# A change to a kernel

A Trainium2 kernel in raw Bass. Each change is traced through the code before it is run; then its result is given, and at the end why.

## The inputs

From the reference program:

~~~python
D_MODEL = 1024
BATCH = 1
SEQ = 256
DEPTH = 1
N_META = 16
BLOCK = 128
PAD_FRONT = BLOCK - N_META
N_HEADS = 8
QK_NOPE = 64
QK_ROPE = 32
V_DIM = 64
Q_LORA = 256
KV_LORA = 128
ROPE_THETA = 10000.0
ATTN_SCALE = (QK_NOPE + QK_ROPE) ** -0.5
ATTN_WIDTH = N_HEADS * V_DIM
CONV_DIM = 512
CONV_GROUPS = 8
CONV_W = 3
MIX_WIDTH = ATTN_WIDTH + CONV_DIM
IN_COLS = Q_LORA + KV_LORA + QK_ROPE + 3 * CONV_DIM
SPLITS = [Q_LORA, Q_LORA + KV_LORA, Q_LORA + KV_LORA + QK_ROPE,
          Q_LORA + KV_LORA + QK_ROPE + CONV_DIM, Q_LORA + KV_LORA + QK_ROPE + 2 * CONV_DIM]
N_GROUPS = 4
EXPERTS_PER_GROUP = 8
N_EXPERTS = N_GROUPS * EXPERTS_PER_GROUP
TOP_K = 2
D_FF = 256
EPS = 1e-6
NEG_INF = -1e30
LRU_WIDTH = D_MODEL
LRU_BLOCKS = 16
LRU_BLOCK_W = LRU_WIDTH // LRU_BLOCKS
LRU_C = 8.0
CONV_W_2 = 4
ATT_HEADS = 16
ATT_HEAD_DIM = 64
ATT_WIDTH = ATT_HEADS * ATT_HEAD_DIM
Q_BLOCK = 128
D_FF_2 = 4 * D_MODEL
PLE_DIM = 256
NORM_EPS = 1e-6
IN_WIDTH = sum(IN_SPLITS)
def setup_inputs(seed=0):
    out = dict(first_inputs(seed))
    for name, value in second_inputs(seed + 1).items():
        if name != "x":
            out[name + "_2"] = value
    return out
def setup_inputs(seed=0):
    import zlib
    import numpy as np
    out = dict(_drawn_inputs(seed))
    spreads = {}
    factors = {'b_group_router': 4.257,
     'b_expert_router': 2.755,
     'norm_mix_g_2': 7.537,
     'conv_b_2': 3.743,
     'b_rgate_2': 31.076,
     'b_igate_2': 23.48,
     'norm_mlp_g_2': 16.132,
     'norm_ple_g_2': 200.0,
     'norm_final_g_2': 22.251,
     'p_2': 8.426,
     'w_ple_gate_2': 18.304,
     'w_ple_2': 8.485}
    for name, (base, spread) in spreads.items():
        noise = np.random.default_rng([zlib.crc32(name.encode()), seed]).standard_normal(out[name].shape)
        drawn = base * np.exp(spread * noise) if base else spread * noise
        out[name] = __import__('jax').numpy.asarray(drawn.astype(out[name].dtype))
    for name, factor in factors.items():
        out[name] = (out[name] * factor).astype(out[name].dtype)
    return out
~~~

## The kernel

This version passes the check below. Parts that the changes do not touch are left out, as marked.

~~~python
import math
from contextlib import ExitStack
import numpy as np
import concourse.bass as bass
from concourse import mybir
F32 = mybir.dt.float32
F32R = mybir.dt.float32r
BF16 = mybir.dt.bfloat16
I32 = mybir.dt.int32
U32 = mybir.dt.uint32
ALU = mybir.AluOpType
ACT = mybir.ActivationFunctionType
AX = mybir.AxisListType
P = 128
D = 1024
DC = D // P
S = 256
META = 16
T = S + META
TT = S // P
EPS = 1e-6
HEADS, NOPE, ROPE, VD = 8, 64, 32, 64
QD = NOPE + ROPE
Q_LORA, KV_LORA, CONV = 256, 128, 512
ATTN = HEADS * VD
# ... lines 26 to 38 left out
SLAB = 2048
RING = 12
RING2 = 8
NB = 4
# ... lines 43 to 51 left out
FIRST1 = {name: min(u for u, (i, _, _) in enumerate(UNITS1) if i == s) for s, (name, _) in enumerate(SLABS1)}
WOVEN = FIRST1["xin0"]
# ... lines 54 to 69 left out
U_V, U_GLRU, U_GATT, U_BRL, U_BRA, U_OUT, U_P, U_MLP, U_PLE = 32, 40, 48, 56, 64, 72, 80, 82, 146
# ... lines 71 to 74 left out
def offsets(table):
    at, out = 0, {}
# ... lines 77 to 83 left out
SQ_AT, _ = offsets(NORMS)
NORM_NO = {name: i for i, (name, _) in enumerate(NORMS)}
NCH = dict(NORMS)
SPLITS = [("cq", 2), ("ckv", 1), ("shared", 2), ("y_lru", 8), ("p2", 2), ("y_att", 8)]
SP_AT, _ = offsets(SPLITS)
NSP = dict(SPLITS)
IN_PLACE = ("y_lru", "y_att")
VALUE_AT, _ = offsets([(name, 0 if name in IN_PLACE else n) for name, n in SPLITS])
def build(nc, A, out):
    ctx = ExitStack()
    with ctx:
# ... lines 95 to 106 left out
        def mark(name):
            engine = next(e for e, names in MARKS.items() if name in names)
            return ev(f"{engine}_mark"), MARKS[engine].index(name) + 1
# ... lines 110 to 115 left out
        def ev(name):
            if name not in made:
                made[name] = ctx.enter_context(nc.semaphore(name))
            return made[name]
# ... lines 120 to 125 left out
        HH = sb("HH", [P, 2, S], F32R)
        HL = sb("HL", [P, 2, S], F32R)
# ... lines 128 to 131 left out
        cos_t = sb("cos_t", [P, T])
        sin_t = sb("sin_t", [P, T])
        ident = sb("ident", [P, P])
        ones = sb("ones", [P, P])
        before = sb("before", [P, P])
        swap = sb("swap", [QD, QD])
# ... lines 138 to 154 left out
        warm = sb("warm", [1, 5])
        small_lru = sb("small_lru", [P, 5 * DC])
        overflow = sb("overflow", [1, 1], I32)
        ps = ctx.enter_context(nc.psum_tensor("ps", [P, 8, 512], F32))
# ... lines 159 to 168 left out
        kpe = ar(0, T)
        cq = ar(272, 2 * T).rearrange("p (c t) -> p c t", c=2)
# ... lines 171 to 173 left out
        vtok = hT[:].rearrange("p c t -> p (c t)")[:, 0:3 * ATTN].rearrange("p (k n) -> p k n", k=3)
        qcat = ar(3200, HEADS * S).rearrange("p (h t) -> p h t", h=HEADS)
        kcat = ar(5248, HEADS * T).rearrange("p (h t) -> p h t", h=HEADS)
        prob = ar(7424, 2 * T).rearrange("p (b t) -> p b t", b=2)
        def probT(b):
            t = (ar(7968, 3 * P), XT[:].rearrange("p b t -> p (b t)")[:, 0:3 * P])[b]
            return t.rearrange("p (k t) -> p k t", k=3)
        rope_a = ar(272, 2 * S)
        sq1 = lambda k: ar(2176 + T * k, T)
        mix_sq = lambda k: (ar(S * k, S) if k < 4 else (std, rstd, cos_t, sin_t)[k - 4][:, 0:S])
        mixed_scaled = lambda t: (ar(0, D), ar(7424, D))[t]
        mix_std, mix_root = stat[:, 24:28], stat[:, 28:32]
# ... lines 186 to 190 left out
        h1 = ar(2048, TT * D).rearrange("p (k d) -> p k d", k=TT)
# ... lines 192 to 211 left out
        def att_buf(i):
            g = (0, 4, 7)[i // 4]
            at = Z0 + g * SLAB + (i % 4) * 512
# ... lines 215 to 219 left out
        def cum(b):
            at = Z0 + 6 * SLAB + b * 2 * (S + 1)
            return big[:, at:at + 2 * (S + 1)].rearrange("p (h k) -> p h k", h=2)
        def att(b):
            at = (Z0 + 6 * SLAB + 4 * (S + 1), Z0 + 7 * SLAB + 512)[b]
            return big[:, at:at + 2 * S].rearrange("p (h k) -> p h k", h=2)
        def p_tok(t):
            at = Z0 + 7 * SLAB + 1536 + t * 256
            return big[:, at:at + 256]
# ... lines 229 to 234 left out
        mix_hi = [sel_part(0), sel_part(1), xh2[:, 6, :], xh2[:, 7, :], HH[:, 0, :], HH[:, 1, :], xh2[:, 2, :], xh2[:, 3, :]]
        mix_lo = [sel_part(2), sel_part(3), xl2[:, 6, :], xl2[:, 7, :], HL[:, 0, :], HL[:, 1, :], xl2[:, 2, :], xl2[:, 3, :]]
        mix_in = lambda k: yc[:, k, :] if k < 4 else ps[:, (k - 4) // 2, (k % 2) * S:(k % 2 + 1) * S]
        mix_gain = lambda k: g1("conv_out_norm", k) if k < 4 else g1("attn_out_norm", k - 4)
        def in_mix(k):
            return (0, 4, 5, 1, 2, 3, 6, 7).index(k) + 1
        by_row = lambda a: a.rearrange("p (c q) -> p q c", c=DC)
        in_order = lambda a: a.rearrange("p (q c) -> p q c", c=DC)
# ... lines 243 to 248 stand in the diff
            if name == "kv":
                v = s[:, 0:8 * 160].rearrange("p (c n) -> p c n", c=DC)
                o = buf.rearrange("p (c n) -> p c n", c=DC)
                if j == 0:
                    return v[:, :, 0:P], o
                rep = v[:, :, P:P + ROPE].unsqueeze(2).to_broadcast([P, DC, 4, ROPE])
                return rep, buf.rearrange("p (c r n) -> p c r n", c=DC, r=4)
            if name == "uq":
                v = s[:, 0:2 * 768].rearrange("p (c n) -> p c n", c=2)
                return v[:, :, j * QD:(j + 1) * QD], buf[:, 0:2 * QD].rearrange("p (c n) -> p c n", c=2)
            if name == "ukv":
                v = s[:, 0:D].rearrange("p (h two n) -> p two h n", h=HEADS, two=2)
                return v, buf.rearrange("p (two h n) -> p two h n", h=HEADS, two=2)
# ... lines 262 to 284 left out
        def taken1(u_no):
            names = [UNITS1[k][1] for k in range(u_no + 1) if UNITS1[k][1] not in UNCOUNTED]
            mine = names[-1] in BY_VECTOR
            n = sum((x in BY_VECTOR) == mine for x in names)
            return ev("unit_taken_by_vector" if mine else "unit_taken_by_scalar"), n
# ... lines 290 to 318 left out
        def expert_slabs(queue, parity):
            for q in range(QUADS):
                for s in range(parity, RING, 2):
                    if q == 0:
                        last = max(i for i in range(N1) if (i + SHIFT1) % RING == s)
                        queue.wait_ge(ev("unit_split"), LAST1[last] + 1)
# ... lines 325 to 496 left out
        def _(act):
            s = nc.scalar
            act.dma_start(pos_int[0:1, :], A["positions"]).then_inc(ev("pos_loaded"), 16)
            def high1(u_no):
                if u_no >= U1:
                    return
                if u_no >= NB:
                    act.wait_ge(ev("unit_used"), u_no - NB + 1)
                act.wait_ge(*slab1(UNITS1[u_no][0]))
                src, dst = pack1(u_no, WH[:, u_no % NB, :])
                s.activation(dst, src, ACT.Copy).then_inc(ev("unit_high"), 1)
            def high2(v):
                if v >= U2:
                    return
                act.wait_ge(ev("unit_used"), U1 + v - NB + 1)
                act.wait_ge(*slab2(UNITS2[v][0]))
                src, dst = pack2(v, WH[:, v % NB, :])
                s.activation(dst, src, ACT.Copy).then_inc(ev("unit_high"), 1)
            def take1(u_no, dst, func=ACT.Copy, rows=P, n=T, scale=1.0):
                act.wait_ge(ev("unit_used"), u_no + 1)
                s.activation(dst, ps[0:rows, bank1(u_no), 0:n], func, scale=scale).then_inc(ev("unit_taken_by_scalar"), 1)
# ... lines 518 to 521 left out
            def root_of_mean(name, n):
# ... lines 523 to 525 left out
                s.activation(std[:, 0:n], ps[:, 7, 0:n], ACT.Sqrt, scale=1.0 / (NCH[name] * P), bias=EPS)\
                    .then_inc(ev("std_ready"), 1)
            def high_in_place(src, c, units):
                act.wait_ge(ev("unit_used"), U1 + units)
                s.activation(xh2[:, c, :], src[:, c, :], ACT.Copy).then_inc(ev("split_high"), 1)
            def highs(name, dsts, n, wait=None):
                if wait:
                    act.wait_ge(*wait)
                for c, dst in enumerate(dsts):
                    k = SP_AT[name] + c
                    act.wait_ge(ev("split_value"), VALUE_AT[name] + c + 1)
                    s.activation(dst, XT[:, k % 2, 0:n], ACT.Copy).then_inc(ev("split_high"), 1)
            act.wait_ge(*const("ones"))
            square_root_ahead(0)
            for t in range(TT):
# ... lines 541 to 543 left out
                s.activation(xs(1, t), xs(0, t), ACT.Sqrt, scale=1.0 / D, bias=EPS).then_inc(ev("x_std"), 1)
                if t == 0:
                    act.wait_ge(*mark("meta_square"))
# ... lines 547 to 554 left out
            for k in range(1, NB - 1):
                high1(k)
            for k, dst in enumerate((cq[:, 0, :], cq[:, 1, :], ckv, kpe)):
                high1(k + 3)
                if k < 3:
                    act.wait_ge(ev("unit_used"), k + 1)
                    if k < 2:
                        square("cq", k, ps[:, bank1(k), META:T], S)
# ... lines 563 to 565 left out
                if k == 2:
                    root_of_mean("cq", S)
            highs("cq", [HH[:, c, :] for c in range(2)], S)
            def rope_table(j):
                act.wait_ge(ev("angle_reduced"), j + 1)
                s.activation((sin_t, cos_t)[j][NOPE:QD, :], (ang_k, ang)[j][NOPE:QD, :], ACT.Sin)\
                    .then_inc(ev("rope_table"), 1)
            for k in range(4):
                high1(k + 7)
                take1(FIRST1["gc0"] + k, u[:, k, :])
                if k == 0:
                    root_of_mean("ckv", T)
# ... lines 578 to 604 stand in the diff
                    act.wait_ge(ev("prob_turned"), n - 1)
                s.activation(prob[:, b, 0:keys], ps[:, 4 + b, 0:keys], ACT.Exp, scale=-1.0,
                             bias=small[:, 6 + b:7 + b], accum_out=small[:, 8 + b:9 + b]).then_inc(ev("exp_done"), 1)
            def mix_high(k):
                if k < 4:
                    act.wait_ge(ev("unit_taken_by_vector"), 4 + k + 1)
                    if k >= 2:
                        act.wait_ge(ev("unit_used"), WOVEN + 8)
                else:
# ... lines 614 to 626 stand in the diff
                s.activation(probT(b)[0:META, 2, :], ps[0:META, 6 + b, 3 * P:4 * P], ACT.Copy)\
                    .then_inc(ev("probT_ready"), 1)
                if n + 2 < HEADS * TT:
                    exps(n + 2)
                if n % 2 == 0:
                    high1(WOVEN + 3 + n // 2)
                if n in (9, 11, 13, 15):
                    mix_high((n - 9) // 2)
                if n == 10:
                    mix_high(4)
                    mix_high(5)
            high1(WOVEN + 11)
            mix_high(6)
            mix_high(7)
            square_root_ahead(3)
            u0 = FIRST1["or0"]
# ... lines 643 to 656 stand in the diff
                act.wait_ge(ev("mixed"), t + 1)
                s.activation(junk, h1[:, t, :], ACT.Square, accum_out=st(0, t)).then_inc(ev("tok_square"), 1)
                act.wait_ge(ev("tok_square"), t + 1)
                s.activation(st(1, t), st(0, t), ACT.Sqrt, scale=1.0 / D, bias=EPS).then_inc(ev("tok_std"), 1)
                if t == 0:
                    for k in range(3):
                        high1(u0 + 4 + k)
            for t in range(TT):
                act.wait_ge(ev("h_mixed"), t + 1)
                s.activation(junk, h1[:, t, :], ACT.Square, accum_out=st(3, t)).then_inc(ev("tok_square"), 1)
                act.wait_ge(ev("tok_square"), 1 * TT + t + 1)
                s.activation(st(4, t), st(3, t), ACT.Sqrt, scale=1.0 / D, bias=EPS).then_inc(ev("tok_std"), 1)
            of_chunk = lambda c: ps[:, 4 + c % 4, (c // 4) * S:(c // 4 + 1) * S]
            act.wait_ge(ev("unit_used"), FIRST1["or1"] + 2)
# ... lines 671 to 675 left out
            for c in range(DC):
                turned(0, c)
                s.activation(xh2[:, c, :], of_chunk(c), ACT.Copy, scale=g1("pre_ffn_norm", c))\
                    .then_inc(ev("turned_high"), 1)
            act.wait_ge(*mark("ffn_in_root"))
# ... lines 681 to 683 left out
            u0 = FIRST1["shg"]
            high1(u0 + 3)
            high1(u0 + 4)
            act.wait_ge(ev("unit_used"), u0 + 2)
            for t in range(TT):
                s.activation(sact[:, t, :], ps[:, 1 + t, 0:FF], ACT.Silu, scale=st(5, t)).then_inc(ev("sh_gate"), 1)
            high1(u0 + 5)
            def gathered(n, o, c, bank):
                act.wait_ge(ev("gathered"), n + 1)
                for k in range(2):
                    s.activation(xg[:, o % 2, c + k, :], ps[:, bank, k * 2 * SLOTS:(k + 1) * 2 * SLOTS], ACT.Copy,
                                 scale=gain_pc[:, c + k:c + k + 1]).then_inc(ev("xg_by_scalar"), 1)
            act.wait_ge(ev("gain_pc_loaded"), 16)
            def gathered_first(half):
                act.wait_ge(ev("gathered"), 2 * half + 1)
                for c in range(4):
                    s.activation(xg[:, 0, c, half * SLOTS:(half + 1) * SLOTS],
                                 ps[:, (5, 7)[half], c * SLOTS:(c + 1) * SLOTS], ACT.Copy,
                                 scale=gain_pc[:, c:c + 1]).then_inc(ev("xg_by_scalar"), 1)
            gathered_first(0)
            gathered_first(1)
            act.wait_ge(*mark("group_centred"))
            s.activation(r_ge, r_g4, ACT.Exp).then_inc(ev("scalar_mark"), 1)
            act.wait_ge(*mark("pair_diff"))
            s.activation(r_s(5), r_s(4), ACT.Exp).then_inc(ev("scalar_mark"), 1)
# ... lines 709 to 711 left out
            def rows_of(q):
# ... lines 713 to 715 left out
                s.activation(yrow[:, 0:512], ps[:, 2, :], ACT.Copy).then_inc(ev("rows_by_scalar"), 1)
# ... lines 717 to 725 left out
            for q in range(1, QUADS):
# ... lines 727 to 733 left out
                if q == 4:
                    act.wait_ge(*mark("lambda_abs"))
# ... lines 736 to 808 left out
            def sigmoids(n):
                keys = (n % TT + 1) * P
# ... lines 811 to 828 left out
            for n in range(HEADS2):
# ... lines 830 to 833 left out
                keys = (n % TT + 1) * P
# ... lines 835 to 857 left out
            def turned_rows(no, t):
                for k in range(2):
                    act.wait_ge(ev("rows_turned"), 4 * no + 2 * t + k + 1)
                    bank = (4 if no == 0 else 0) + 2 * t + k
# ... lines 862 to 915 left out
        def _(dve):
            v = nc.vector
            steps = [0]
            def chain(ins):
                steps[0] += 1
                ins.then_inc(ev("vector_step"), 1)
                dve.wait_ge(ev("vector_step"), steps[0])
            def low1(u_no):
                if u_no >= U1:
                    return
                dve.wait_ge(ev("unit_high"), u_no + 1)
                src, h = pack1(u_no, WH[:, u_no % NB, :])
                _, dst = pack1(u_no, WL[:, u_no % NB, :])
                v.tensor_tensor(dst, src, h.bitcast(F32), ALU.subtract).then_inc(ev("unit_split"), 1)
# ... lines 930 to 935 left out
                v.tensor_tensor(dst, src, h.bitcast(F32), ALU.subtract).then_inc(ev("unit_split"), 1)
# ... lines 937 to 956 left out
            def low_in_place(name, src, c):
                dve.wait_ge(ev("split_high"), SP_AT[name] + c + 1)
# ... lines 959 to 967 left out
            v.tensor_tensor_reduce(meta_junk[0:META, :], x_tok[0:META, 2, :], x_tok[0:META, 2, :], 1.0, 0.0, ALU.mult,
                                   ALU.add, xs(0, 2)[0:META, :]).then_inc(ev("vector_mark"), 1)
            dve.wait_ge(ev("pos_loaded"), 16)
            v.tensor_scalar(pos_row[0:1, META:T], pos_int[0:1, :], float(META), None, ALU.add)\
                .then_inc(ev("vector_mark"), 1)
# ... lines 973 to 975 left out
            dve.wait_ge(*mark("meta_std"))
# ... lines 977 to 997 left out
            rows = slice(NOPE, QD)
            angp = ps[rows, 6, 0:T]
            kr_a = rope_a[rows, 0:T]
            def reduce_angle(k):
# ... lines 1002 to 1008 left out
                for part in (p2, p3):
                    chain(v.scalar_tensor_tensor(out=dst[rows, :], in0=tmp, scalar=-part, in1=dst[rows, :],
                                                 op0=ALU.mult, op1=ALU.add))
                chain(v.tensor_scalar(dst[rows, :], dst[rows, :], turn * two_pi, lim, ALU.add, ALU.min))
                v.tensor_scalar(dst[rows, :], dst[rows, :], -lim, None, ALU.max).then_inc(ev("angle_reduced"), 1)
            for k in range(1, 5):
                low1(k)
            dve.wait_ge(*mark("angles"))
            reduce_angle(0)
            low1(5)
            reduce_angle(1)
            low1(6)
            root("cq", S)
            split("cq", scaled([cq[:, c, META:T] for c in range(2)], [g1("q_norm", c) for c in range(2)], S),
                  ch(HL, 0, 2), S, ch(HH, 0, 2))
            low1(7)
            root("ckv", T)
            split("ckv", scaled([ckv], [g1("kv_norm")], T), [KL[:, 0:T]], T, [KH[:, 0:T]])
            for k in range(8, 11):
                low1(k)
            dve.wait_ge(ev("vrows_turned"), 2)
            v.tensor_copy(vec2[:], ps[:, 4, 0:NV2]).then_inc(ev("vecs_ready"), 1)
            dve.wait_ge(*mark("router_high"))
            v.tensor_tensor(router_lo, w_router, router_hi.bitcast(F32), ALU.subtract)\
                .then_inc(ev("vector_mark"), 1)
# ... lines 1034 to 1046 stand in the diff
                    dve.wait_ge(ev("q_roped"), j)
                dve.wait_ge(ev("q_swapped"), j + 1)
# ... lines 1049 to 1055 stand in the diff
            def take_woven(i):
                un = WOVEN + i
                dve.wait_ge(ev("unit_used"), un + 1)
                if i < 4:
                    v.tensor_tensor(u[:, i, :], ps[:, bank1(un), 0:T], u[:, i, :], ALU.mult)\
                        .then_inc(ev("unit_taken_by_vector"), 1)
                    dve.wait_ge(ev("unit_taken_by_vector"), i + 1)
                    w = lambda tap: g1("conv_w", 4 * tap + i)
                    chain(v.tensor_scalar(yc[:, i, :], u[:, i, META:T], w(2), None, ALU.mult))
                    for back in (1, 2):
                        chain(v.scalar_tensor_tensor(out=yc[:, i, :], in0=u[:, i, META - back:T - back],
                                                     scalar=w(2 - back), in1=yc[:, i, :], op0=ALU.mult, op1=ALU.add))
                else:
                    v.tensor_tensor(yc[:, i - 4, :], ps[:, bank1(un), META:T], yc[:, i - 4, :], ALU.mult)\
                        .then_inc(ev("unit_taken_by_vector"), 1)
            def mix_low(k):
                dve.wait_ge(ev("mix_high"), in_mix(k))
                if k < 4:
                    dve.wait_ge(ev("unit_taken_by_vector"), 4 + k + 1)
                else:
                    dve.wait_ge(ev("mix_square"), in_mix(k | 1))
# ... lines 1077 to 1086 stand in the diff
                if n == 0:
                    dve.wait_ge(*const("masks"))
                if n >= 2:
                    dve.wait_ge(ev("exp_done"), n - 1)
# ... lines 1091 to 1117 stand in the diff
                    mix_low(4)
                    mix_low(5)
            mix_low(3)
            low1(WOVEN + 11)
            mix_low(6)
            mix_low(7)
            u0 = FIRST1["or0"]
            low1(u0)
            low1(u0 + 1)
            dve.wait_ge(*mark("mix_std"))
            v.reciprocal(mix_root, mix_std).then_inc(ev("vector_mark"), 1)
            low1(u0 + 2)
            low1(u0 + 3)
            dve.wait_ge(ev("gain_mix_loaded"), 16)
            dve.wait_ge(ev("h_loaded"), 16 * TT)
            dve.wait_ge(*mark("mix_root"))
            for t in range(TT):
                dve.wait_ge(*((ev("mix_summed"), 2) if t == 0 else (ev("unit_used"), u0 + 4)))
                dve.wait_ge(ev("conv_kept"), t + 1)
                h_t = h1[:, t, :].rearrange("p (b n) -> p b n", b=2)
                v.scalar_tensor_tensor(out=h_t, in0=ps[:, 2 * t:2 * t + 2, :], scalar=mix_root[:, 2 + t:3 + t], in1=h_t,
                                       op0=ALU.mult, op1=ALU.add).then_inc(ev("mixed"), 1)
# ... lines 1140 to 1143 left out
                v.scalar_tensor_tensor(out=h1[:, t, :], in0=mixed_scaled(t), scalar=st(2, t), in1=h_tok[:, t, :],
                                       op0=ALU.mult, op1=ALU.add).then_inc(ev("h_mixed"), 1)
                low1(u0 + 4 + t)
            dve.wait_ge(ev("tok_std"), 2 * TT)
            v.reciprocal(st(5), st(4)).then_inc(ev("vector_mark"), 1)
# ... lines 1149 to 1154 left out
            u0 = FIRST1["shg"]
# ... lines 1156 to 1159 left out
            dve.wait_ge(*mark("routed"))
            dve.wait_ge(*const("rank_or"))
            dve.wait_ge(ev("router_loaded"), 64)
            dve.wait_ge(*mark("ffn_in_root"))
# ... lines 1164 to 1174 left out
            v.tensor_tensor(r_g4, glog, bc(r_s(0), GROUPS), ALU.subtract).then_inc(ev("vector_mark"), 1)
# ... lines 1176 to 1195 left out
            v.tensor_tensor(r_m, r_oh1, r_oh2, ALU.add).then_inc(ev("vector_mark"), 1)
            v.tensor_tensor(r_s(4), top8[:, :, 1], top8[:, :, 0], ALU.subtract).then_inc(ev("vector_mark"), 1)
# ... lines 1198 to 1226 left out
            v.tensor_scalar(overflow[:], r_s(8)[0:1, 0:1], CAP + 0.5, None, ALU.is_gt).then_inc(ev("vector_mark"), 1)
# ... lines 1228 to 1280 left out
                v.tensor_tensor(sc(1), lam, sc(0), ALU.min).then_inc(ev("vector_mark"), 1)
# ... lines 1282 to 1415 left out
            def mask(n):
                keys = (n % TT + 1) * P
# ... lines 1418 to 1425 left out
            for n in range(HEADS2):
                j, qt = divmod(n, TT)
                keys = (qt + 1) * P
# ... lines 1429 to 1464 left out
            def low_rows(no, t):
                for k in range(2):
                    dve.wait_ge(ev("rows_high"), 4 * no + 2 * t + k + 1)
                    bank = (4 if no == 0 else 0) + 2 * t + k
# ... lines 1469 to 1488 left out
            def add_and_scale(t, n, value, gain, done):
                part = slice(n * 512, (n + 1) * 512)
# ... lines 1491 to 1555 left out
        def _(pe):
            mm = nc.tensor.matmul
# ... lines 1558 to 1561 left out
            def columns(b, bank, hi, lo, n, step=P, chunks=DC, arrived=None, arriving=DC, event="split_low"):
                for c in range(chunks):
                    if arrived is not None and c < arriving:
                        pe.wait_ge(ev(event), arrived + c + 1)
# ... lines 1566 to 1569 left out
            def unit1(u_no, hi, lo, n, arrived=None, **k):
                pe.wait_ge(ev("unit_split"), u_no + 1)
                if u_no >= 4:
                    pe.wait_ge(*taken1(u_no - 4))
                columns(u_no % NB, bank1(u_no), hi, lo, n, arrived=arrived, **k).then_inc(ev("unit_used"), 1)
            def woven_unit(u_no, c0, c1):
                if c0 == 0:
                    pe.wait_ge(ev("unit_split"), u_no + 1)
                    if u_no >= WOVEN + 2:
                        pe.wait_ge(ev("unit_taken_by_vector"), u_no - WOVEN - 1)
                b = u_no % NB
                for c in range(c0, c1):
                    w = slice(c * P, (c + 1) * P)
                    last = triple(ps[:, bank1(u_no), 0:T], WH[:, b, w], WL[:, b, w], xh1[:, c, :], xl1[:, c, :], c == 0,
                                  c == DC - 1)
                if c1 == DC:
                    last.then_inc(ev("unit_used"), 1)
            def norm(name, n):
                if NORM_NO[name]:
                    pe.wait_ge(ev("std_ready"), NORM_NO[name])
# ... lines 1590 to 1596 left out
            first = lambda c: tr(ps[:, c, META:META + P], x_tok[:, 0, c * P:(c + 1) * P], ident[:])
# ... lines 1598 to 1605 left out
            for c in range(DC):
                tr(ps[:, c, 0:META], x_tok[0:META, 2, c * P:(c + 1) * P], ident[0:META, 0:META])
            pe.wait_ge(ev("x_normed"), 3)
            for c in range(DC):
                tr(ps[:, c, META + P:T], x_tok[:, 1, c * P:(c + 1) * P], ident[:]).then_inc(ev("x_turned"), 1)
            pe.wait_ge(*const("ones"))
            pe.wait_ge(*const("swap"))
            for k in range(8):
                unit1(k, xh1, xl1, T, arrived=0 if k < 2 else None, event="x_low")
                if k == 0:
                    pe.wait_ge(*const("meta_pos"))
                    pe.wait_ge(*mark("pos_ready"))
                    mm(ps[0:QD, 6, 0:T], inv_row[0:1, 0:QD], pos_row[0:1, :], start=True, stop=True)\
                        .then_inc(ev("tensor_mark"), 1)
                if k == 2:
                    norm("cq", S)
                if k == 3:
                    pe.wait_ge(ev("vec2_loaded"), 16 * len(VEC2))
                    tr(ps[:, 4, 0:NV2], vrow2[0:NV2, :], ident[0:NV2, 0:NV2]).then_inc(ev("vrows_turned"), 1)
                if k == 4:
                    norm("ckv", T)
                if k == 5:
# ... lines 1628 to 1665 stand in the diff
                mm(ps[:, k, :], KH[:, tk], WH[:, b, w], start=True, stop=False)
# ... lines 1667 to 1740 stand in the diff
            def triple_rows(o, h, l, b, n, first, last, skip=False):
                w = slice(n * 512, (n + 1) * 512)
# ... lines 1743 to 1766 stand in the diff
                    mm(ps[:, bank, 0:width], flat[:, 0:P], flat[:, 0:width], start=True, stop=True)
            def turn_rows(x, no):
                for t in range(TT):
                    if no == 0 and t == 1:
                        keep_busy(18, 1)
                    pe.wait_ge(ev("tok_normed" if no else "h_mixed"), t + 1)
                    for k in range(4):
# ... lines 1774 to 1779 left out
            turn_rows(h1, 0)
            pe.wait_ge(*mark("router_low"))
            nr = GROUPS + EXPERTS
            for c in range(DC):
# ... lines 1784 to 1786 left out
                for t in range(TT):
                    tk = slice(t * P, (t + 1) * P)
                    mm(ps[:, 3 * t, 0:2 * nr], xh2[:, c, tk], router[:, c, :], start=c == 0, stop=False,
                       skip_group_check=True)
                    last = mm(ps[:, 3 * t, 0:nr], xl2[:, c, tk], router_hi[:, c, :], start=False, stop=c == DC - 1,
                              skip_group_check=True)
            last.then_inc(ev("tensor_mark"), 1)
            u0 = FIRST1["shg"]
            def shared_unit(k, c0=0, c1=4):
                pe.wait_ge(ev("unit_split"), u0 + k + 1)
                up, j = divmod(k, 2)
                b = (u0 + k) % NB
                for c in range(4 * j + c0, 4 * j + c1):
                    w = slice((c % 4) * FF, (c % 4 + 1) * FF)
                    for t in range(TT):
                        tk = slice(t * P, (t + 1) * P)
# ... lines 1803 to 1810 left out
            pe.wait_ge(*mark("chosen_ready"))
# ... lines 1812 to 1814 left out
            mm(o(1), before[:], r_m[:, 1, :], start=False, stop=True).then_inc(ev("tensor_mark"), 1)
            mm(o(2), ones[:], r_m[:, 0, :], start=True, stop=False)
            mm(o(2), ones[:], r_m[:, 1, :], start=False, stop=True).then_inc(ev("tensor_mark"), 1)
# ... lines 1818 to 1903 left out
            for k in range(2):
                un = u0 + 4 + k
                pe.wait_ge(ev("unit_split"), un + 1)
                for t in range(TT):
                    tk = slice(t * P, (t + 1) * P)
# ... lines 1909 to 2016 left out
            def token_unit(v_no, c, t, hi, lo, banks, first, last):
                pe.wait_ge(ev("unit_split"), U1 + v_no + 1)
                tk = slice(t * P, (t + 1) * P)
# ... lines 2020 to 2030 left out
            def z_scores(n):
                j, qt = divmod(n, TT)
                keys = (qt + 1) * P
# ... lines 2034 to 2041 left out
            def weigh_values(n):
                j, qt = divmod(n, TT)
                nk = qt + 1
                pe.wait_ge(ev("attT_ready"), n + 1)
                if qt == 0 and j:
                    pe.wait_ge(ev("y_att_taken"), j)
                for h in range(2):
                    o = ps[64 * h:64 * h + 64, 4, qt * P:(qt + 1) * P]
                    for k in range(nk):
                        a = (h * nk + k) * P
                        last = mm(o, vtok2[:, k, (2 * j + h) * DH2:(2 * j + h + 1) * DH2], attT(n % 2)[:, a:a + P],
                                  start=k == 0, stop=k == nk - 1, skip_group_check=True)
                last.then_inc(ev("y_att"), 1)
            def gate_rows(n, t):
                i = n // 2
                un = U_GATT + i
# ... lines 2058 to 2062 left out
                tk = slice(t * P, (t + 1) * P)
# ... lines 2064 to 2070 left out
            for n in range(HEADS2):
                j, qt = divmod(n, TT)
# ... lines 2073 to 2202 left out
~~~

## The check

Each version is built for the chip and then run in the instruction-level simulator with its race detector on. The run must end, and the outputs must be finite and agree with the reference within bounds. A version can fail by a data race, a semaphore race, a deadlock, NaN or inf, wrong values, a read of memory that it has not written, or a refusal by the build. The simulator fills memory that was never written with NaN and refuses most reads of bytes that still belong to an earlier tile. The race detector takes semaphore waits and drains, with what follows from them, as order. Queue order serves between TensorE's matmuls and transposes, except in the row-tile case below; on another engine it does not order a compute instruction's write after an earlier compute instruction's read, whatever the distance. It also counts as data races, when nothing orders them, two engines on one PSUM bank and 32-partition quadrant, reads included; two matmuls from different row tiles of one tiling mode into one bank and quadrant; and two Pool instructions in which different Q7 cores both read or both write the same 16 partitions, the cores being counted from each operand's start partition. A wait on an engine's compute instruction covers its earlier compute instructions. Most reads of SBUF or PSUM bytes last written under another tensor's name are refused, padding included.

## Change 1, to the kernel above

~~~diff
--- before.py
+++ after.py
@@ -243,6 +243,13 @@
         def pcn(ap, c=DC):
             return ap.rearrange("(c p) n -> p c n", p=P)
         w_in, w_uq, w_ukv, w_out = A["w_in"][0], A["w_uq"][0], A["w_ukv"][0], A["w_out"][0]
+        def turn1(n):
+            pair, i = divmod(n, 2 * TT)
+            return 2 * pair + i % 2, i // 2
+        def swap_bank(j):
+            return (4, 5, 1, 1)[j]
+        def keys_of_turn(n):
+            return META + (turn1(n)[1] + 1) * P
         def pack1(u_no, buf):
             i, name, j = UNITS1[u_no]
             s = slot((i + SHIFT1) % RING)
@@ -578,27 +585,35 @@
                     highs("ckv", [KH[:, 0:T]], T, (ev("k_padded"), 2))
                 if k == 1:
                     rope_table(0)
+                if k == 3:
+                    rope_table(1)
                 if k == 2:
                     act.wait_ge(ev("router_loaded"), 64)
                     s.activation(router_hi, w_router, ACT.Copy).then_inc(ev("scalar_mark"), 1)
             u0 = FIRST1["uq"]
             for k in range(HEADS):
-                high1(u0 + 3 + k)
-                if k == 2:
-                    rope_table(1)
+                if u0 + 3 + k < WOVEN:
+                    high1(u0 + 3 + k)
                 take1(u0 + k, qcat[0:QD, k, :], rows=QD, n=S, scale=SCALE1)
+            high1(WOVEN)
             for h in range(HEADS):
                 act.wait_ge(ev("nope_keys"), h + 1)
                 if h == 0:
                     act.wait_ge(ev("rope_table"), 2)
+                if h == 4:
+                    high1(WOVEN + 1)
                 s.activation(kcat[0:NOPE, h, :], ps[0:NOPE, h % 4, 0:T], ACT.Copy)\
                     .then_inc(ev("nope_keys_taken"), 1)
-            for k in range(3):
+            s.activation(warm[0:1, 2:3], ones[0:1, 0:1], ACT.Exp)
+            def take_value_rows(k):
                 act.wait_ge(*((ev("values"), k + 1) if k < 2 else (ev("unit_used"), FIRST1["ukv"] + 1)))
                 s.activation(vtok[:, k, :], ps[:, k, :], ACT.Copy).then_inc(ev("values_ready"), 1)
-            high1(WOVEN + 2)
+            def spread_keys(h0, h1_):
+                act.wait_ge(*mark("rope_keys"))
+                first = kcat[NOPE:QD, 0, :].unsqueeze(1).to_broadcast([ROPE, h1_ - h0, T])
+                s.activation(kcat[NOPE:QD, h0:h1_, :], first, ACT.Copy).then_inc(ev("keys_spread"), 1)
             def exps(n):
-                keys = META + (n % TT + 1) * P
+                keys = keys_of_turn(n)
                 b = n % 2
                 act.wait_ge(ev("neg_max"), n + 1)
                 if n >= 2:
@@ -614,13 +629,19 @@
                     act.wait_ge(ev("att_out"), HEADS if k < 6 else HEADS * TT)
                 s.activation(mix_hi[k], mix_in(k), ACT.Copy, scale=mix_gain(k)).then_inc(ev("mix_high"), 1)
                 s.activation(mix_sq(k), mix_in(k), ACT.Square).then_inc(ev("mix_square"), 1)
+            for k in range(3):
+                take_value_rows(k)
             exps(0)
+            high1(WOVEN + 2)
             exps(1)
+            spread_keys(2, 4)
             for n in range(HEADS * TT):
+                if n in (1, 3):
+                    spread_keys(n + 3, n + 5)
                 act.wait_ge(ev("prob_turned"), n + 1)
                 if n >= 2:
-                    act.wait_ge(ev("att_out"), n - 1)
-                full = n % TT + 1
+                    act.wait_ge(ev("att_out"), n - n % 2)
+                full = turn1(n)[1] + 1
                 b = n % 2
                 s.activation(probT(b)[:, 0:full, :], ps[:, 6 + b, 0:full * P].rearrange("p (k t) -> p k t", k=full),
                              ACT.Copy)
@@ -643,14 +664,14 @@
             high1(u0)
             high1(u0 + 1)
             act.wait_ge(*mark("mix_sums"))
-            s.activation(mix_std, ps[:, 3, 504:508], ACT.Sqrt, scale=1.0 / CONV, bias=EPS).then_inc(ev("scalar_mark"), 1)
+            s.activation(mix_std, ps[:, 5, 504:508], ACT.Sqrt, scale=1.0 / CONV, bias=EPS).then_inc(ev("scalar_mark"), 1)
             high1(u0 + 2)
             high1(u0 + 3)
             act.wait_ge(*mark("mix_root"))
             two_banks = lambda a: a.rearrange("p (b n) -> p b n", b=2)
             for t in range(TT):
                 act.wait_ge(*((ev("mix_summed"), 1) if t == 0 else (ev("unit_used"), u0)))
-                s.activation(two_banks(h1[:, t, :]), ps[:, 4 + 2 * t:6 + 2 * t, :], ACT.Copy, scale=mix_root[:, t:t + 1])\
+                s.activation(two_banks(h1[:, t, :]), ps[:, 2 + 4 * t:4 + 4 * t, :], ACT.Copy, scale=mix_root[:, t:t + 1])\
                     .then_inc(ev("conv_kept"), 1)
             junk2 = junk.rearrange("p (b n) -> p b n", b=2)
             for t in range(TT):
@@ -1034,13 +1055,16 @@
             u0 = FIRST1["uq"]
             for k in range(6):
                 low1(u0 + 3 + k)
-            dve.wait_ge(*mark("kpe_swapped"))
-            dve.wait_ge(ev("rope_table"), 2)
-            v.tensor_tensor(kr_a, ps[rows, 5, 0:T], sin_t[rows, :], ALU.mult).then_inc(ev("vector_mark"), 1)
-            chain(v.tensor_tensor(kpe[rows, :], kpe[rows, :], cos_t[rows, :], ALU.mult))
-            dve.wait_ge(*mark("kpe_sines"))
-            v.tensor_tensor(kcat[rows, :, :], kpe[rows, :].unsqueeze(1).to_broadcast([ROPE, HEADS, T]),
-                            kr_a.unsqueeze(1).to_broadcast([ROPE, HEADS, T]), ALU.add).then_inc(ev("vector_mark"), 1)
+                if k == 1:
+                    dve.wait_ge(*mark("kpe_swapped"))
+                    dve.wait_ge(ev("rope_table"), 2)
+                    v.tensor_tensor(kr_a, ps[rows, 5, 0:T], sin_t[rows, :], ALU.mult).then_inc(ev("vector_mark"), 1)
+                    chain(v.tensor_tensor(kpe[rows, :], kpe[rows, :], cos_t[rows, :], ALU.mult))
+                if k == 3:
+                    dve.wait_ge(*mark("kpe_sines"))
+                    v.tensor_tensor(kcat[rows, 0:2, :], kpe[rows, :].unsqueeze(1).to_broadcast([ROPE, 2, T]),
+                                    kr_a.unsqueeze(1).to_broadcast([ROPE, 2, T]), ALU.add)\
+                        .then_inc(ev("vector_mark"), 1)
             dve.wait_ge(*mark("rope_keys"))
             def rope_queries(j):
                 if j:
@@ -1049,7 +1073,7 @@
                 qq = qcat[rows, 2 * j:2 * j + 2, :]
                 both = lambda t: t[rows, META:T].unsqueeze(1).to_broadcast([ROPE, 2, S])
                 tmp = rope_a[rows, :].rearrange("p (h t) -> p h t", h=2)
-                sw = ps[rows, 4 + j, :].rearrange("p (h t) -> p h t", h=2)
+                sw = ps[rows, swap_bank(j), :].rearrange("p (h t) -> p h t", h=2)
                 chain(v.tensor_tensor(tmp, sw, both(sin_t), ALU.mult))
                 chain(v.tensor_tensor(qq, qq, both(cos_t), ALU.mult))
                 v.tensor_tensor(qq, qq, tmp, ALU.add).then_inc(ev("q_roped"), 1)
@@ -1077,10 +1101,10 @@
                 v.scalar_tensor_tensor(out=mix_lo[k], in0=mix_in(k), scalar=mix_gain(k), in1=mix_hi[k].bitcast(F32),
                                        op0=ALU.mult, op1=ALU.subtract).then_inc(ev("mix_low"), 1)
             rope_queries(0)
+            rope_queries(1)
             low1(WOVEN)
-            rope_queries(1)
             def negative_max(n):
-                keys = META + (n % TT + 1) * P
+                keys = keys_of_turn(n)
                 b = n % 2
                 sc = ps[:, 4 + b, 0:keys]
                 dve.wait_ge(ev("scores"), n + 1)
@@ -1091,27 +1115,30 @@
                 v.tensor_tensor_reduce(sc, sc, masks[:, META + S - keys:META + S], -1.0, 3e38, ALU.add, ALU.min,
                                        small[:, 6 + b:7 + b]).then_inc(ev("neg_max"), 1)
             def normalise(n):
-                keys = META + (n % TT + 1) * P
+                keys = keys_of_turn(n)
                 b = n % 2
                 dve.wait_ge(ev("exp_done"), n + 1)
                 chain(v.reciprocal(small[:, 10 + b:11 + b], small[:, 8 + b:9 + b]))
                 v.tensor_scalar(prob[:, b, 0:keys], prob[:, b, 0:keys], small[:, 10 + b:11 + b], None, ALU.mult)\
                     .then_inc(ev("prob_ready"), 1)
             negative_max(0)
-            rope_queries(2)
             negative_max(1)
+            low1(WOVEN + 1)
             normalise(0)
-            low1(WOVEN + 1)
-            rope_queries(3)
             low1(WOVEN + 2)
             for n in range(HEADS * TT):
                 if n + 2 < HEADS * TT:
                     negative_max(n + 2)
                 if n + 1 < HEADS * TT:
                     normalise(n + 1)
+                if n == 14:
+                    take_woven(7)
                 if n % 2 == 0:
                     low1(WOVEN + 3 + n // 2)
-                    take_woven(n // 2)
+                    if n < 14:
+                        take_woven(n // 2)
+                if n in (1, 5):
+                    rope_queries(2 + n // 4)
                 if n in (10, 12, 14):
                     mix_low((n - 10) // 2)
                 if n == 11:
@@ -1628,38 +1655,34 @@
                     pe.wait_ge(ev("unit_taken_by_scalar"), 4)
                     mm(ps[0:QD, 5, 0:T], swap[:], kpe[0:QD, :], start=True, stop=True).then_inc(ev("tensor_mark"), 1)
             u0 = FIRST1["uq"]
-            for k in range(HEADS):
-                unit1(u0 + k, HH, HL, S, arrived=SP_AT["cq"] if k == 0 else None, chunks=2, step=QD)
             def swap_queries(j):
                 pe.wait_ge(*taken1(u0 + 2 * j + 1))
                 if j == 0:
                     pe.wait_ge(ev("vecs_ready"), 2)
                 if j == 1:
                     pe.wait_ge(*mark("kpe_sines"))
-                if j == 2:
-                    pe.wait_ge(ev("angle_reduced"), 2)
                 if j == 3:
-                    pe.wait_ge(ev("std_ready"), 2)
-                mm(ps[0:QD, 4 + j, :], swap[:], qcat[0:QD, 2 * j:2 * j + 2, :].rearrange("p h t -> p (h t)"),
+                    pe.wait_ge(ev("q_roped"), 3)
+                mm(ps[0:QD, swap_bank(j), :], swap[:], qcat[0:QD, 2 * j:2 * j + 2, :].rearrange("p h t -> p (h t)"),
                    start=True, stop=True).then_inc(ev("q_swapped"), 1)
-            swap_queries(0)
+            for k in range(HEADS):
+                unit1(u0 + k, HH, HL, S, arrived=SP_AT["cq"] if k == 0 else None, chunks=2, step=QD)
+                if k in (4, 6):
+                    swap_queries(k // 2 - 2)
             uk = FIRST1["ukv"]
             pe.wait_ge(ev("unit_split"), uk + 1)
             pe.wait_ge(ev("split_low"), SP_AT["ckv"] + 1)
             pe.wait_ge(ev("k_padded"), 2)
-            pe.wait_ge(*taken1(uk - 1))
             b = uk % NB
             for h in range(HEADS):
-                if h >= 4:
+                if h < 4:
+                    pe.wait_ge(*taken1(u0 + 4 + h))
+                else:
                     pe.wait_ge(ev("nope_keys_taken"), h - 3)
                 w = slice(h * NOPE, h * NOPE + P)
                 triple(ps[:, h % 4, 0:T], WH[:, b, w], WL[:, b, w], KH[:, 0:T], KL[:, 0:T], True, True)\
                     .then_inc(ev("nope_keys"), 1)
-                if h == 3:
-                    swap_queries(1)
-                    swap_queries(2)
-                    swap_queries(3)
-            for k in range(3):
+            def make_values(k):
                 w = slice(HEADS * NOPE, UNIT)
                 tk = slice(k * P, (k + 1) * P)
                 pe.wait_ge(ev("nope_keys_taken"), 4 + k + 1)
@@ -1667,74 +1690,50 @@
                 mm(ps[:, k, :], KH[:, tk], WL[:, b, w], start=False, stop=False)
                 mm(ps[:, k, :], KL[:, tk], WH[:, b, w], start=False, stop=True)\
                     .then_inc(ev("values" if k < 2 else "unit_used"), 1)
-            pe.wait_ge(ev("nope_keys_taken"), HEADS)
             def scores(n):
-                h, qt = divmod(n, TT)
-                keys = META + (qt + 1) * P
+                h, qt = turn1(n)
+                keys = keys_of_turn(n)
                 if n >= 2:
                     pe.wait_ge(ev("exp_done"), n - 1)
                 if n < 2:
                     pe.wait_ge(*mark("rope_keys"))
+                    pe.wait_ge(ev("nope_keys_taken"), n + 1)
                     pe.wait_ge(ev("q_roped"), n + 1)
-                elif h % 2 == 0 and qt == 0:
-                    pe.wait_ge(ev("q_roped"), h // 2 + 1)
+                elif n % 4 == 0:
+                    pe.wait_ge(ev("q_roped"), n // 4 + 1)
+                    pe.wait_ge(ev("keys_spread"), n // 4)
                 mm(ps[:, 4 + n % 2, 0:keys], qcat[0:QD, h, qt * P:(qt + 1) * P], kcat[0:QD, h, 0:keys],
                    start=True, stop=True).then_inc(ev("scores"), 1)
             def turn_probs(n):
-                qt = n % TT
+                qt = turn1(n)[1]
                 b = n % 2
                 pe.wait_ge(ev("prob_ready"), n + 1)
                 if n >= 2:
                     pe.wait_ge(ev("probT_ready"), n - 1)
                 else:
-                    pe.wait_ge(ev("q_roped"), 3 + n)
+                    pe.wait_ge(*((ev("angle_reduced"), 2) if n == 0 else (ev("std_ready"), 2)))
                 for k in range(qt + 1):
                     tr(ps[:, 6 + b, k * P:(k + 1) * P], prob[:, b, k * P:(k + 1) * P], ident[:])
                 tr(ps[0:META, 6 + b, 3 * P:4 * P], prob[:, b, (qt + 1) * P:(qt + 1) * P + META], ident[:])\
                     .then_inc(ev("prob_turned"), 1)
-            def weigh_values(n):
-                h, qt = divmod(n, TT)
-                pe.wait_ge(ev("probT_ready"), n + 1)
-                j = h // 2
+            def weigh_pair(m):
+                j, qt = divmod(m, TT)
+                pe.wait_ge(ev("probT_ready"), 2 * m + 2)
                 at = (j % 2) * S + qt * P
-                o = ps[(h % 2) * VD:(h % 2 + 1) * VD, j // 2, at:at + P]
-                vs = slice(h * VD, (h + 1) * VD)
-                pT = probT(n % 2)
+                o = lambda e: ps[e * VD:(e + 1) * VD, j // 2, at:at + P]
+                vs = lambda e: slice((2 * j + e) * VD, (2 * j + e + 1) * VD)
                 for k in range(qt + 1):
-                    mm(o, vtok[:, k, vs], pT[:, k, :], start=k == 0, stop=False, skip_group_check=True)
-                mm(o, vtok[0:META, qt + 1, vs], pT[0:META, 2, :], start=False, stop=True, skip_group_check=True)\
-                    .then_inc(ev("att_out"), 1)
+                    for e in range(2):
+                        mm(o(e), vtok[:, k, vs(e)], probT(e)[:, k, :], start=k == 0, stop=False, skip_group_check=True)
+                for e in range(2):
+                    mm(o(e), vtok[0:META, qt + 1, vs(e)], probT(e)[0:META, 2, :], start=False, stop=True,
+                       skip_group_check=True).then_inc(ev("att_out"), 1)
             def mix_sum(branch):
                 pe.wait_ge(ev("mix_added"), branch + 1)
                 for t in range(TT):
                     at = 504 + 2 * branch + t
-                    last = mm(ps[:, 3, at:at + 1], mix_sq(4 * branch)[:, t * P:(t + 1) * P], ones[:, 0:1],
+                    last = mm(ps[:, 5, at:at + 1], mix_sq(4 * branch)[:, t * P:(t + 1) * P], ones[:, 0:1],
                               start=True, stop=True, skip_group_check=True)
-                return last
-            scores(0)
-            woven_unit(WOVEN, 0, 4)
-            scores(1)
-            woven_unit(WOVEN, 4, DC)
-            pe.wait_ge(ev("values_ready"), 3)
-            for n in range(HEADS * TT):
-                un, part = WOVEN + 1 + n // 2, 4 * (n % 2)
-                if n + 2 < HEADS * TT:
-                    scores(n + 2)
-                turn_probs(n)
-                if n < 14:
-                    woven_unit(un, part, part + 2)
-                if n:
-                    weigh_values(n - 1)
-                if n < 14:
-                    woven_unit(un, part + 2, part + 4)
-            weigh_values(HEADS * TT - 1)
-            def mix_rows(k, t, banks):
-                un = FIRST1["or2"] + k
-                pe.wait_ge(ev("unit_split"), un + 1)
-                tk = slice(t * P, (t + 1) * P)
-                for n in range(2):
-                    last = triple_rows(ps[:, banks + 2 * t + n, :], mix_hi[k][:, tk], mix_lo[k][:, tk], un % NB, n,
-                                       k % 4 == 0, k % 4 == 3)
                 return last
             def used_after(last):
                 last.then_inc(ev("unit_used"), 1)
@@ -1743,24 +1742,55 @@
                 mm(o, h, WH[:, b, w], start=first, stop=False, skip_group_check=skip)
                 mm(o, l, WH[:, b, w], start=False, stop=False, skip_group_check=skip)
                 return mm(o, h, WL[:, b, w], start=False, stop=last, skip_group_check=skip)
+            def mix_rows(k, t, bank):
+                un = FIRST1["or2"] + k
+                pe.wait_ge(ev("unit_split"), un + 1)
+                tk = slice(t * P, (t + 1) * P)
+                for n in range(2):
+                    last = triple_rows(ps[:, bank + n, :], mix_hi[k][:, tk], mix_lo[k][:, tk], un % NB, n,
+                                       k % 4 == 0, k % 4 == 3)
+                return last
+            def mix_conv(k, t):
+                pe.wait_ge(ev("mix_low"), in_mix(k))
+                return mix_rows(k, t, (2, 6)[t])
+            scores(0)
+            make_values(0)
+            scores(1)
+            make_values(1)
+            make_values(2)
+            pe.wait_ge(ev("nope_keys_taken"), HEADS)
+            woven_unit(WOVEN, 0, DC)
+            pe.wait_ge(ev("values_ready"), 3)
+            for n in range(HEADS * TT):
+                un, part = WOVEN + 1 + n // 2, 4 * (n % 2)
+                if n + 2 < HEADS * TT:
+                    scores(n + 2)
+                if n and n % 2 == 0:
+                    weigh_pair(n // 2 - 1)
+                turn_probs(n)
+                if n < 14:
+                    woven_unit(un, part, part + 4)
+                else:
+                    if n == 14:
+                        pe.wait_ge(ev("unit_taken_by_vector"), 8)
+                    mix_conv(n - 14, 0)
+                if n in (0, 4):
+                    swap_queries(2 + n // 4)
+            weigh_pair(HEADS * TT // 2 - 1)
+            mix_conv(2, 0)
+            mix_conv(3, 0).then_inc(ev("mix_summed"), 1)
             for k in range(4):
-                pe.wait_ge(ev("mix_low"), in_mix(k))
-                for t in range(TT):
-                    last = mix_rows(k, t, 4)
-                    if k == 3 and t == 0:
-                        last.then_inc(ev("mix_summed"), 1)
-                used_after(last)
+                used_after(mix_conv(k, 1))
                 if k == 2:
-                    pe.wait_ge(ev("unit_taken_by_vector"), 8)
                     mix_sum(0)
                     mix_sum(1).then_inc(ev("tensor_mark"), 1)
             pe.wait_ge(ev("mix_low"), in_mix(7))
             for k in range(4, 8):
                 last = mix_rows(k, 0, 0)
             last.then_inc(ev("mix_summed"), 1)
-            pe.wait_ge(*mark("mix_std"))
+            pe.wait_ge(ev("conv_kept"), 1)
             for k in range(4, 8):
-                used_after(mix_rows(k, 1, 0))
+                used_after(mix_rows(k, 1, 2))
             def keep_busy(n, bank, width=512):
                 flat = router[:].rearrange("p c n -> p (c n)")
                 for _ in range(n):
~~~

### Trace

1. The hunks, in order.
 - Helpers `turn1`, `swap_bank` and `keys_of_turn` are added.
 - ACT: `rope_table(1)` moves into the gc loop. `high1(WOVEN)`, `high1(WOVEN+1)` and `high1(WOVEN+2)` move. A warm Exp is added, and so is `spread_keys`, with semaphore `keys_spread`. The probT wait becomes `att_out >= n - n%2`. `mix_std` reads bank 5, and conv copies read banks 2:4 and 6:8.
 - DVE: the key rope moves into the uq loop and covers heads 0 and 1 only. `rope_queries` 2 and 3 move to n=1 and n=5, reading bank 1. `take_woven(7)` moves ahead of the low at n=14.
 - PE: swaps move, nope-key waits split, and `make_values` follows `scores`. `weigh_pair` replaces `weigh_values`, `mix_sum` goes to bank 5, and conv rows for t=0 start at n=14 in banks 2,3. The final t=1 rows wait on `conv_kept`.

2. Turn mapping: n=0..3 gives (h0,q0), (h1,q0), (h0,q1), (h1,q1); n=15 gives (h7,q1). `keys_of_turn` is 144, 144, 272, 272. Scores, mask, exp and normalise all use it, and the transpose uses `turn1`. Parity b equals the head's parity, so `probT(e)` in `weigh_pair` is head 2j+e. m=7 gives j=3, qt=1. Values and columns match.

3. Key rope on DVE. `kr_a` lies over `cq`. Are `cq`'s reads finished? The cq split's low waits for highs that wait for `split_value`, so they are. `kpe` is rewritten after `kpe_swapped`, which is PE's read. ACT reaches `rope_table` 2 at gc k=3; its `angle_reduced` 2 needs only DVE lows up to 5. PE's kpe swap precedes the uq units, so no cycle forms. Vector mark order (kpe_sines, then rope_keys) is kept.

4. Do heads 2..7 get roped keys? ACT copies head 0's rows after `mark("rope_keys")`: (2,4) before the loop, (4,6) at n=1, (6,8) at n=3, giving counts 1, 2, 3. `scores` at n=4, 8, 12 waits `keys_spread` 1, 2, 3 and `q_roped` 2, 3, 4. Heads 0 and 1 come from DVE. Nope halves: turns 0 and 1 wait for n+1, and `nope_keys_taken >= HEADS` stands before scores(2). The source is not in the written range, and the broadcast is a legal ACT read on partitions 64..95.

5. Nope keys, h<4: bank h, with wait `taken1(u0+4+h)`. Eight units precede uq, so units 12..15 fall in banks 0..3 if `bank1` is u%4 there. `bank1` itself is left out; `unit1`'s wait on u-4 fits that. `make_values(k)` writes bank k after `nope_keys_taken` 5+k, the take of head 4+k from that bank. Its `b` and `swap_queries`' `u0` are still uk%NB and uq when called.

6. Woven unit W is written before `values_ready` 3. Could it share bank 2 with `values` row 2? The earlier order also issued it before that wait, and only banks 2 and 3 can serve the woven pair beside 0, 1 and 4 to 7, so W fits bank 3. That inference leans on hidden `bank1`. Bank 3's last nope read is covered by `nope_keys_taken` HEADS. W+1 follows `values_ready` 3.

7. Bank 1 swaps. swap(2) at PE n=0 follows `values_ready` 3. DVE n=1 reads it. swap(3) at PE n=4 waits `q_roped` 3. DVE n=5 reads. The first attention write to bank 1 is `weigh_pair(4)` at n=10, and `scores(12)` in that same trip comes first with `q_roped` 4. Ordered. Bank 4 waits `vecs_ready` 2 and bank 5 `kpe_sines`; scores 0 and 1 wait `q_roped` 1 and 2. Banks 6 and 7 are now guarded in `turn_probs` by `angle_reduced` 2 and `std_ready` 2.

8. Start-up progress.
 - ACT: `high1(W)` needs `unit_used` W-3, W+1 needs W-2, W+2 needs W-1. All are uq units, already issued. ACT takes value rows before `exps(0)`; PE's `make_values(1)` and `(2)` come after `scores(1)`, which needs only `q_roped` 2 and keys taken.
 - DVE does both ropes before `low1(W)`, whose high stands before the nope loop. `normalise(0)` precedes `low1(W+2)`, while `high1(W+2)` follows `exps(0)`. PE n=0 gets `unit_split` W+2 from `low1(W+1)`. Nothing closes a cycle.

9. Loop, middle trip n=8. PE: scores(10) needs `exp_done` 9; `weigh_pair(3)` needs `probT_ready` 8, ACT trip 7; `att_out` becomes 8. ACT trip 8 needs exactly 8 before rewriting `probT(0)`, trip 9 needs 8. Both probT buffers were read by then. ACT n=10 `mix_high(4)` also needs 8, which covers pairs 0 and 1, bank 0 complete; PE then writes bank 1. Unit W+5 at n=8 needs four vector takes, from DVE trip 6.

10. Interleaved accumulation in `weigh_pair`: e=0 writes partitions 0..63 and e=1 64..127 of one bank. The Trainium skill's PSUM page has first_mm clear only the written quadrants, so neither clears the other's bits. Each operand starts at row 0, with no second row tile of one mode.

11. Last trips. `mix_conv(0,0)` at n=14 writes banks 2,3 after `unit_taken_by_vector` 8. DVE n=14 gives it by `take_woven(7)`, which needs W+7 from PE n=13. Its weights W+8 were split at DVE n=10. `mix_conv(1,0)` needs `mix_low` 4, DVE n=12, from `mix_high(1)` at ACT n=11. (2,0) and (3,0) need lows 5 and 6 and splits W+11 and W+12; `high1(W+11)` needs `unit_used` W+8, reached at n=13. Four conv units fit the four buffers, since later highs wait for `used_after`.

12. Tail banks. Conv t=1 writes 6,7 after `weigh_pair(7)`'s `probT_ready` 16. `mix_sum` writes bank 5: `turn_probs(15)` followed `prob_ready` 16, hence `exp_done` 16. Rows 4..7 for t=0 write banks 0,1 after `mix_low` 8, itself behind the squares. For t=1 they write 2,3 after `conv_kept` 1. ACT's second copy waits `unit_used` u0, which includes `mix_conv(3,1)`. DVE reads 0:2 and 2:4, as written.

13. Does `turn_rows` overwrite banks 6 and 7 while ACT still copies them? It waits `h_mixed` 1; that value uses `st(2,0)`, from `tok_std`, issued on ACT after both conv copies. Part of the DVE wait is left out, but the scale must come that way. Bank 5's `mix_std` read precedes too.

14. Reused SBUF: `mix_sq(0..3)` overlaps `kpe` and `rope_a`. ACT n=9 waits for five vector takes, DVE n=8, after `rope_queries(3)` at n=5. cos_t and sin_t are overwritten only after `att_out` 16. The other users of `warm` are left out; only ACT evidently writes it.

15. No fault found. The riskiest new access is the swap of queries 6 and 7 through bank 1, closed by `pe.wait_ge(ev("q_roped"), n // 4 + 1)` in scores(12) before `weigh_pair(4)`. The residual risk is the hidden `bank1` and `warm`. The forecast is a pass.

Verdict before the run: it passes the check (chance of passing: 85 in 100).

### Result

The version passed the check. It also gave the right result on a Trainium2 chip.

## Why change 1 passed

A near version failed with a data race:

~~~text
PsumBankConflict: PSUM bank conflict (core 0): PE WRITE(ps) and the earlier Activation READ(ps) both use PSUM bank 3, partitions 0-31, and nothing orders them: the earlier instruction is Activation instruction #69 and engine PE is only synchronized with Activation instructions through #68.
Prior Instruction I-776 : ACT Activation wait:S[nope_keys]>=8 out=[dt.float32@big_set+31728:[[33024, 64], [1, 272]]] in=[dt.float32@ps_set+1536:[[4096, 64], [1, 272]], 0, 1, 0] func=ActivationFunctionType.Copy  update:S[nope_keys_taken]++1
[cut]
~~~

From that version to this one:

~~~diff
--- before.py
+++ after.py
@@ -1759,4 +1759,5 @@
             make_values(1)
             make_values(2)
+            pe.wait_ge(ev("nope_keys_taken"), HEADS)
             woven_unit(WOVEN, 0, DC)
             pe.wait_ge(ev("values_ready"), 3)
~~~

The tightest place is PSUM bank 3 as the nope keys end. Head h uses `ps[:, h % 4, 0:T]`, so ACT's copy of head 7 reads bank 3. `make_values(2)` waits only for `4 + k + 1` = 7 of `nope_keys_taken`, which covers head 6. The line that holds is `pe.wait_ge(ev("nope_keys_taken"), HEADS)` before `woven_unit(WOVEN, 0, DC)`: it waits for the eighth copy. Before the change the same wait stood ahead of all the scores and the first woven unit; the change moves it down.

The near version lacks that line. Its message names an ACT copy that waits `S[nope_keys]>=8` and reads `ps_set+1536`, which is 3 × 512, bank 3. PE is synchronized only through #68, and this copy is #69. The PE write is not named; it is likely the first matmul of `woven_unit(WOVEN, 0, DC)`, the call right after the missing wait. The values write banks 0 to 2 only.

The deciding rule, stated by the PSUM page and by the message: PE writing while ScalarE reads one bank and 32-partition quadrant must be ordered. On a chip that page gives `PSUM_COLLISION` and wrong data if the two overlap; the near version on a chip is not run.

The trace in hindsight. The forecast was right. Step 6 decided it: it placed the first woven unit in bank 3 by inference from the hidden `bank1`, and named `nope_keys_taken` HEADS as the cover. The message agrees with both. Step 15 ranked the bank 1 swap as riskiest; the near run shows bank 3 was at least as exposed.

Step 8 is false where it says scores(1) "needs only `q_roped` 2 and keys taken": it also waits `mark("rope_keys")`, which DVE passes before the first query rope, so no cycle follows.

Steps 5 and 6 rested on `bank1`, step 13 on left-out DVE waits, step 14 on unseen users of `warm`. The pass settles these for the simulator, and the chip run gave the right result.

To carry over. When work is moved ahead of a wait that covered all readers of several PSUM banks, check for each bank that the next TensorE write waits for the last copy from that bank; a count one short leaves the final reader unordered.
